# A change to a kernel

A Trainium2 kernel in Tile. Each change is traced through the code before it is run; then its result is given, and at the end why.

## The inputs

From the reference program:

~~~python
D_MODEL = 1024
BATCH = 1
SEQ = 256
DEPTH = 1
GRID_W = 64
CTX_LEN = 256
HGRN_HEADS = 4
HGRN_DK = 128
HGRN_DV = 128
HGRN_W = HGRN_HEADS * HGRN_DK
GLA_HEADS = 4
GLA_DK = 64
GLA_DV = 128
GLA_WK = GLA_HEADS * GLA_DK
GLA_WV = GLA_HEADS * GLA_DV
GLA_GATE_RANK = 16
GLA_GATE_NORMALIZER = 16.0
CHUNK = 64
IN_SIZES = (HGRN_W, HGRN_W, HGRN_W, HGRN_W, HGRN_W,
            GLA_WK, GLA_WK, GLA_WV, GLA_GATE_RANK, GLA_GATE_RANK, GLA_WV,
            D_MODEL, D_MODEL)
IN_DIM = sum(IN_SIZES)
N_EXPERTS = 32
TOP_K = 4
D_EXPERT = 1024
SWIGLU_LIMIT = 7.0
SWIGLU_ALPHA = 1.702
MOE_BLOCK = 256
NORM_EPS = 1e-6
kernel_name = "hybrid_hgrn2_gla_moe_prefix_dit"
_drawn_inputs = setup_inputs
def setup_inputs(seed: int = 0) -> dict:
    key = jax.random.key(seed)
    ks = jax.random.split(key, 27)
    nrm = lambda k, shape, s: jax.random.normal(k, shape, jnp.float32) * s
    gain = lambda k, shape: 1.0 + 0.02 * jax.random.normal(k, shape, jnp.float32)
    D, E, F = D_MODEL, N_EXPERTS, D_EXPERT
    return {
        "x": nrm(ks[0], (BATCH, SEQ, D), 1.0),
        "c": nrm(ks[1], (BATCH, D), 1.0),
        "ctx": nrm(ks[2], (BATCH, CTX_LEN, D), 1.0),
        "c_ctx": nrm(ks[3], (D,), 1.0),
        "w_ada": nrm(ks[4], (DEPTH, D, 6 * D), 0.5 * D ** -0.5),
        "b_ada": nrm(ks[5], (DEPTH, 6 * D), 0.01),
        "g_pre_mix": gain(ks[6], (DEPTH, D)),
        "g_post_mix": gain(ks[7], (DEPTH, D)),
        "g_pre_ffn": gain(ks[8], (DEPTH, D)),
        "g_post_ffn": gain(ks[9], (DEPTH, D)),
        "w_in": nrm(ks[10], (DEPTH, D, IN_DIM), D ** -0.5),
        "hgrn_lb": nrm(ks[11], (DEPTH + 1, 2, HGRN_W), 0.1),
        "hgrn_norm_w": gain(ks[12], (DEPTH, HGRN_DV)),
        "gla_gk_w2": nrm(ks[13], (DEPTH, 2, GLA_GATE_RANK, GLA_WK), GLA_GATE_RANK ** -0.5),
        "gla_gk_b": nrm(ks[14], (DEPTH, 2, GLA_WK), 0.1),
        "gla_norm_w": gain(ks[15], (DEPTH, GLA_DV)),
        "w_up_a": nrm(ks[16], (DEPTH, HGRN_W, D), HGRN_W ** -0.5),
        "w_up_b": nrm(ks[17], (DEPTH, GLA_WV, D), GLA_WV ** -0.5),
        "w_o": nrm(ks[18], (DEPTH, D, D), D ** -0.5),
        "w_router": nrm(ks[19], (DEPTH, D, E), D ** -0.5),
        "b_router": nrm(ks[20], (DEPTH, E), 0.01),
        "w_gate": nrm(ks[21], (DEPTH, E, D, F), D ** -0.5),
        "b_gate": nrm(ks[22], (DEPTH, E, F), 0.01),
        "w_up": nrm(ks[23], (DEPTH, E, D, F), D ** -0.5),
        "b_up": nrm(ks[24], (DEPTH, E, F), 0.01),
        "w_down": nrm(ks[25], (DEPTH, E, F, D), F ** -0.5),
        "b_down": nrm(ks[26], (DEPTH, E, D), 0.01),
    }
def setup_inputs(seed=0):
    import zlib
    import numpy as np
    out = dict(_drawn_inputs(seed))
    spreads = {}
    factors = {'g_post_mix': 4.354,
     'g_post_ffn': 8.0,
     'hgrn_norm_w': 7.767,
     'gla_norm_w': 4.674,
     'b_router': 2.9,
     'b_gate': 8.0,
     'b_up': 8.0,
     'b_down': 8.0}
    for name, (base, spread) in spreads.items():
        noise = np.random.default_rng([zlib.crc32(name.encode()), seed]).standard_normal(out[name].shape)
        drawn = base * np.exp(spread * noise) if base else spread * noise
        out[name] = __import__('jax').numpy.asarray(drawn.astype(out[name].dtype))
    for name, factor in factors.items():
        out[name] = (out[name] * factor).astype(out[name].dtype)
    return out
~~~

## The kernel

This version passes the check below. Parts that the changes do not touch are left out, as marked.

~~~python
from contextlib import ExitStack
import concourse.bass as bass
import concourse.tile as tile
from concourse import mybir
from concourse.masks import make_identity
from concourse._compat import with_exitstack
F32 = mybir.dt.float32
F32R = mybir.dt.float32r
I32 = mybir.dt.int32
BF16 = mybir.dt.bfloat16
U32 = mybir.dt.uint32
AF = mybir.ActivationFunctionType
ALU = mybir.AluOpType
AX = mybir.AxisListType
ENG = mybir.EngineType
PSUM = bass.MemoryType.PSUM
P = 128
D = 1024
KT = D // P
L = 256
T = 512
NB = T // P
EPS = 1e-6
NE = 32
SLOTS = 64
NG = 2
UNIT = 2048
URGENT = 2000
RING_A = 4
RING_B = 8
RING_C = 4
RING_X = 2
RING_D = 2
REST = 12
ROWS_ACT = 4
BLOCKS = (0, 2, 1, 3)
C_ZB, C_IA, C_OGA, C_QB, C_VB, C_R, C_OGB, C_MGA, C_MGB = (
# ... lines 38 to 47 left out
):
    nc = tc.nc
    dbg = dbg or (lambda name, ap: None)
    def bcast_row(ap, n):
        return bass.AP(tensor=ap.tensor, offset=ap.offset, ap=[[0, P], [1, n]])
    def mm(o, a, b, start, stop):
        nc.tensor.matmul(o, lhsT=a, rhs=b, start=start, stop=stop, skip_group_check=True)
    def mm3(o, a, b, start, stop):
        mm(o, a[0], b[0], start, False)
        mm(o, a[0], b[1], False, False)
        mm(o, a[1], b[0], False, stop)
    def tr(o, i, n=P):
        nc.tensor.transpose(o, i, ident[:n, :n])
    const = ctx.enter_context(tc.tile_pool(name="const", bufs=1, side="left"))
    rings = [ctx.enter_context(tc.tile_pool(name="ring_a", bufs=RING_A, side="left"))]
    slots = [0] * RING_A
    scan_ctx = ExitStack()
    scan = scan_ctx.enter_context(tc.tile_pool(name="scan", bufs=1, side="left"))
    mix_ctx, mid_ctx = ExitStack(), ExitStack()
    mix = mix_ctx.enter_context(tc.tile_pool(name="mix", bufs=1, side="right"))
    mid = mid_ctx.enter_context(tc.tile_pool(name="mid", bufs=1, side="right"))
    ps_ctx = ExitStack()
    pb = ps_ctx.enter_context(tc.tile_pool(name="pb", bufs=3, space=PSUM))
    px = ps_ctx.enter_context(tc.tile_pool(name="px", bufs=2, space=PSUM))
    psc = ps_ctx.enter_context(tc.tile_pool(name="psc", bufs=1, space=PSUM))
    po = ps_ctx.enter_context(tc.tile_pool(name="po", bufs=2, space=PSUM))
    stream = []
    loaded = {}
    at = {"load": 0, "take": 0, "done": 0, "turn": 0, "bank": 0}
    def cols(key, w, c0, n=256):
        stream.append((key, w[:, c0:c0 + n].rearrange("(kt p) n -> p kt n", p=P)))
    def rows_(key, w, k0, n):
        stream.append((key, w[k0 * P:(k0 + n) * P, :].rearrange("(kt p) n -> p kt n", p=P)))
    def load_more():
        while at["load"] < min(at["done"] + len(slots), len(stream)):
            key, src = stream[at["load"]]
            pool = rings[slots[at["turn"] % len(slots)]]
            at["turn"] += 1
            t = pool.tile([P, UNIT], F32, name="wt")
            v = t.rearrange("p (k n) -> p k n", k=src.shape[1])
            nc.sync.dma_start(v, src)
            loaded[key] = v
            at["load"] += 1
    def ring(name, n):
        return ctx.enter_context(tc.tile_pool(name=name, bufs=n, side="left", reuse_waits="tile"))
    def grow(pool, n):
        rings.append(pool)
        slots[:] = [len(rings) - 1] * n + slots[at["turn"] % len(slots):] + slots[:at["turn"] % len(slots)]
        at["turn"] = 0
    def take(key, hold=False):
        assert stream[at["take"]][0] == key, (stream[at["take"]][0], key)
        if not hold:
            at["done"] = at["take"]
        load_more()
        at["take"] += 1
        return loaded.pop(key)
    def both(name, w, c0):
        for h in range(2):
            cols(f"{name}{h}", w, c0 + 256 * h)
    def ada_col(j, h):
        cols(f"ada{j}{h}", w_ada[0], 512 * j + 256 * h)
    later = [(j, h) for j in (6, 7, 8, 9, 4, 5, 10, 11) for h in range(2)]
    spread = {}
    def unit(name, h, w, c0, ada=0):
        cols(f"{name}{h}", w, c0 + 256 * h)
        spread[f"{name}{h}"] = [later.pop(0) for _ in range(min(ada, len(later)))]
        for j, i in spread[f"{name}{h}"]:
            ada_col(j, i)
# ... lines 116 to 119 left out
    for nm, c0, n in (("zb", C_ZB, 2), ("ia", C_IA, 2), ("qkb", C_QB, 1), ("vb", C_VB, 2), ("oga", C_OGA, 1),
                      ("ogb", C_OGB, 0), ("mga0", C_MGA, 0), ("mga1", C_MGA + 512, 0), ("mgb0", C_MGB, 0),
                      ("mgb1", C_MGB + 512, 0)):
        for h in range(2):
            unit(nm, h, w_in[0], c0, n)
    for nm, w in (("upa", w_up_a), ("upb", w_up_b)):
        for h in range(2):
            cols(f"{nm}{h}", w[0], 512 * h, 512)
    for h in range(4):
        cols(f"wo{h}", w_o[0], 256 * h)
    def expert_units(nm, e):
        w = {"g": w_gate, "u": w_up, "d": w_down}[nm]
        for k in range(4):
            if nm == "d" and e == NE - 1:
                cols(f"{nm}{e}{k}", w[0, e], 256 * BLOCKS[k])
            else:
                rows_(f"{nm}{e}{k}", w[0, e], 2 * k, 2)
# ... lines 137 to 145 left out
    x_sb = mid.tile([P, 2, D], F32, name="v_a")
    ctx_sb = mid.tile([P, 2, D], F32, name="v_b")
# ... lines 148 to 150 left out
    rows = scan.tile([116, P], F32, name="rows")
# ... lines 152 to 157 left out
    ident = const.tile([P, P], F32, name="ident")
    make_identity(nc, ident)
    ones = scan.tile([P, P], F32, name="ones")
    nc.vector.memset(ones, 1.0)
    half = const.tile([P, 8], F32, name="half")
    nc.vector.memset(half, -0.5)
    mask_f = scan.tile([P, P], F32, name="mask_f")
    mask_b = scan.tile([P, P], F32, name="mask_b")
# ... lines 166 to 169 left out
    iota_s = const.tile([P, SLOTS], F32, name="iota_s")
    nc.gpsimd.iota(iota_s, pattern=[[1, SLOTS]], base=0, channel_multiplier=0,
                   allow_small_or_imprecise_dtypes=True)
    iota_e = iota_s[:, :NE]
    ones_h = const.tile([P, P], BF16, name="ones_h")
    nc.vector.memset(ones_h, 1.0)
    before_h = const.tile([P, P], BF16, name="before_h")
    nc.gpsimd.affine_select(out=before_h, in_=ones_h, pattern=[[1, P]], compare_op=ALU.is_ge, fill=0.0,
                            base=-1, channel_multiplier=-1)
    sel2 = const.tile([P, 2], F32, name="sel2")
# ... lines 180 to 182 left out
    rmask = scan.tile([P, T], F32, name="rmask")
    nc.vector.memset(rmask, 1.0)
    nc.vector.memset(rmask.rearrange("p (b t) -> p b t", t=P)[:, :, 0:1], 0.0)
    pm = [scan.tile([P, 4, P], F32, name=f"pm{d}") for d in range(2)]
    for d in range(2):
        nc.gpsimd.memset(pm[d], 0.0)
    def rsqrt_mean(dst, ss, n):
        nc.vector.tensor_scalar(dst, ss, 1.0 / n, EPS, op0=ALU.mult, op1=ALU.add)
        nc.gpsimd.tensor_tensor(dst, dst, half[:, :dst.shape[1]], op=ALU.pow)
    par_ps = px.tile([P, 4, P], F32, name="px")
    tr(par_ps[:, 0, 0:116], rows, 116)
    par = const.tile([P, 116], F32, name="par")
# ... lines 195 to 198 left out
    cst = scan.tile([P, KT, 32], F32, name="cst")
    nc.gpsimd.memset(cst, 0.0)
    csig = scan.tile([P, 16], F32, name="csig")
# ... lines 202 to 207 left out
    c_silu = const.tile([P, KT], F32, name="c_silu")
    nc.vector.tensor_copy(c_silu, cst[:, :, 0])
    one = const.tile([P, 1], F32, name="one")
    nc.vector.memset(one, 1.0)
    xn_t = [scan.tile([P, KT // 2, T], F32, name=nm) for nm in ("lf", "cum")]
    for i in range(4):
        src = (x_sb if i < 2 else ctx_sb)[:, i % 2]
        xn = scan.tile([P, D], F32, name=("kt20", "kt21", "qt0", "qt1")[i])
        ss = scan.tile([P, 1], F32, name="ss", bufs=4)
        nc.scalar.activation(scan.tile([P, D], F32, name=f"sp{i % 2}"), src, AF.Square, accum_out=ss)
        rs = scan.tile([P, 1], F32, name="rs", bufs=4)
        rsqrt_mean(rs, ss, D)
        nc.vector.tensor_scalar(xn, src, rs, None, op0=ALU.mult)
        for g in range(2):
            pt = px.tile([P, 4, P], F32, name="px")
# ... lines 223 to 229 left out
    mod = const.tile([P, 48, 2], F32, name="mod")
    def ada_rows(j, h):
        w = take(f"ada{j}{h}")
        ps = px.tile([P, 512], F32, name="px")
        for k in range(KT):
            g = 32 * (k % 4)
            mm(ps[g:g + 32, 0:256], cst[:, k, :], w[:, k, :], k < 4, k >= 4)
        ar = mix.tile([P, 256], F32, name="ar", bufs=2)
        nc.scalar.copy(ar, ps[:, 0:256])
        return ar
    def ada_cols(j, h):
        ar = ada_rows(j, h)
        pc = px.tile([P, 4, P], F32, name="px")
        for cc in range(2):
            mm(pc[:, cc, 0:2], ar[:, cc * P:(cc + 1) * P], sel2, True, True)
        s = slice(4 * j + 2 * h, 4 * j + 2 * h + 2)
        nc.vector.tensor_tensor(mod[:, s, :], pc[:, 0:2, 0:2], bada_t[:, s].unsqueeze(2).to_broadcast([P, 2, 2]),
                                op=ALU.add)
    def gate_rows(i, ps, dst):
        gc = const.tile([P, KT], F32, name="gc", bufs=2)
        nc.vector.tensor_mul(gc, mod[:, 16 + 24 * i:24 + 24 * i, 0], gains[:, i])
        for g in range(2):
            pg = ps()
            for k in range(4):
                mm(pg[:, k * P:(k + 1) * P], gc[:, 4 * g + k:4 * g + k + 1].to_broadcast([P, P]), ident, True, True)
            nc.scalar.copy(dst[:, g * 512:(g + 1) * 512], pg)
    unfinished = []
    def finish_ada():
        while unfinished:
            j, h, part = unfinished.pop(0)
            pc = px.tile([P, 4, P], F32, name="px")
            for cc in range(2):
                mm(pc[:, 0, cc:cc + 1], part[:, cc * P:(cc + 1) * P], one, True, True)
            s = slice(4 * j + 2 * h, 4 * j + 2 * h + 2)
            nc.vector.tensor_add(mod[:, s, 0], pc[:, 0, 0:2], bada_t[:, s])
    def between(key):
        finish_ada()
        for j, h in spread[key]:
            w = take(f"ada{j}{h}")
            part = mix.tile([P, 256], F32, name="ar", bufs=2)
            nc.vector.tensor_scalar(part, w[:, 0], c_silu[:, 0:1], None, op0=ALU.mult)
            for k in range(1, KT):
                nc.vector.scalar_tensor_tensor(part, w[:, k], c_silu[:, k:k + 1], part, op0=ALU.mult, op1=ALU.add)
            unfinished.append((j, h, part))
    def split(src):
        kk, n = src.shape[1:]
        pairs = []
        with tc.high_priority(offset=URGENT):
            for k0 in range(0, kk, kk // 2):
                hi, lo = (mix.tile([P, kk // 2, n], F32R, name=nm, bufs=3) for nm in ("whi", "wlo"))
                s = src[:, k0:k0 + kk // 2]
                nc.scalar.copy(hi, s)
                nc.vector.tensor_sub(lo, s, hi.bitcast(F32))
                pairs += [(hi[:, k], lo[:, k]) for k in range(kk // 2)]
        return pairs
    a1 = scan.tile([P, KT, 2], F32, name="a1")
    h_hi = [(mix, mid)[s].tile([P, KT, L], F32R, name=f"h_hi{s}") for s in range(2)]
    h_lo = [(mix, mid)[s].tile([P, KT, L], F32R, name=f"h_lo{s}") for s in range(2)]
    acc_z = [pb.tile([P, 512], F32, name="pb") for _ in range(3)] + [psc.tile([P, 512], F32, name="psc")]
    acc_q = [po.tile([P, 512], F32, name="po") for _ in range(2)]
    def ada_next(i):
        for j in (i // 2, 2 + i // 2):
            ada_cols(j, i % 2)
# ... lines 293 to 318 left out
    lmax = scan.tile([P, 8], F32, name="lmax")
    nc.vector.tensor_max(lmax, lbv[:, 0], lbv[:, 1])
    lexp = scan.tile([P, 2, 8], F32, name="lexp")
    nc.vector.tensor_sub(lexp, lbv, lmax.unsqueeze(1).to_broadcast([P, 2, 8]))
    nc.scalar.activation(lexp, lexp, AF.Exp)
    lsum = scan.tile([P, 8], F32, name="lsum")
    nc.vector.tensor_add(lsum, lexp[:, 0], lexp[:, 1])
    nc.vector.reciprocal(lsum, lsum)
    lb = scan.tile([P, 8], F32, name="lb")
    oml = scan.tile([P, 8], F32, name="oml")
    nc.vector.tensor_mul(lb, lexp[:, 0], lsum)
    nc.vector.tensor_scalar(oml, lb, -1.0, 1.0, op0=ALU.mult, op1=ALU.add)
    def proj_t(key, both_streams, evac):
        w = split(take(key))
        n = 2 if both_streams else 1
        for m in range(2):
            ps = pb.tile([P, 512], F32, name="pb")
# ... lines 336 to 343 left out
    def proj_m(key, ntok, evac):
        w = split(take(key))
        for t in range(ntok):
            ps = pb.tile([P, 512], F32, name="pb")
            o = ps[:, :256]
            s = slice((t % 2) * P, (t % 2 + 1) * P)
            for k in range(KT):
                mm3(o, (h_hi[t // 2][:, k, s], h_lo[t // 2][:, k, s]), w[k], k == 0, k == KT - 1)
            with tc.high_priority(offset=URGENT):
                evac(t, o)
        between(key)
    def decays(d, lf, n, kt, kk, q_t, esc, kscale):
        cum = scan.tile([P, 4, T], F32, name="cum")
# ... lines 357 to 365 left out
        tot = scan.tile([P, 4, NB], F32, name="tot")[:, :n]
        ref = scan.tile([P, 4, NB], F32, name="ref")[:, :n]
        wx = scan.tile([P, 3, n], F32, name="wx")
# ... lines 369 to 391 left out
        qt = scan.tile([P, n, L], F32, name=f"qt{d}" if n == 4 else "qt2")
        nc.scalar.activation(qt, cum[:, :n, 0:L], AF.Exp, scale=-esc)
        nc.scalar.activation(cum[:, :n], cum[:, :n], AF.Exp, scale=esc)
        ws = scan.tile([P, 3, n], F32, name=f"ws{n}{d}")
# ... lines 396 to 405 left out
        qz = scan.tile([P, 2, 2, L], F32, name=("q_a", "qz1")[d])
# ... lines 407 to 411 left out
    q_a = scan.tile([P, 4, L], F32, name="q_a")
    br_a = []
    for d in range(2):
        sp = scan.tile([P, 4, T], F32, name=f"sp{d}")
        lf = scan.tile([P, 4, T], F32, name="lf")
        def evac_z(g, o):
            nc.scalar.activation(sp[:, g], o, AF.Sigmoid, scale=-1.0)
            nc.scalar.activation(lf[:, g], o, AF.Sigmoid)
# ... lines 420 to 433 left out
    v_a = mid.tile([P, NB, 512], F32, name="v_a")
    for h in range(2):
        proj_m(f"ia{h}", NB, lambda t, o: nc.scalar.copy(v_a[:, t, h * 256:(h + 1) * 256], o))
    def states(br, n, v):
        gw = 4 // n
        m = P // gw
        res = []
        for d in range(2):
            kt, _, ws = br[d]
            first, second = (0, 1) if d == 0 else (1, 0)
            def keys_t(b):
                pt = px.tile([P, 4, P], F32, name="px")
                for g in range(n):
                    tr(pt[:, g], kt[:, g, b * P:(b + 1) * P])
                ks = scan.tile([P, 4, P], F32, name="ks", bufs=2)
                nc.scalar.copy(ks[:, :n], pt[:, :n])
                return ks
            def outer(blocks):
                kss = [keys_t(b) for b in blocks]
                p_ = px.tile([P, 4, P], F32, name="px")
                for g in range(n):
                    for i, b in enumerate(blocks):
                        for hh in range(gw):
                            hs = slice(m * hh, m * hh + m)
                            h = g * gw + hh
                            mm(p_[hs, g, :], kss[i][:, g, hs], v[:, b, h * P:(h + 1) * P],
                               i == 0, i == len(blocks) - 1)
                return p_[:, :n]
            def wb(i):
                return ws[:, i].unsqueeze(2).to_broadcast([P, n, P])
            sc_ = outer((2, 3))
            s1 = scan.tile([P, n, P], F32, name=f"s1{d}")
            s2 = scan.tile([P, n, P], F32, name=f"s2{d}")
# ... lines 467 to 469 left out
            t_ = scan.tile([P, n, P], F32, name="ks", bufs=2)
# ... lines 471 to 474 left out
    def outputs(br, n, v, st, b):
        gw = 4 // n
        o = po.tile([P, 4, P], F32, name="po")
        ts_ = slice(b * P, (b + 1) * P)
        for d in range(2):
            kt, qt, _ = br[d]
            sc_ = psc.tile([P, 4, P], F32, name="psc")
# ... lines 482 to 492 left out
    def gates(nm, nw):
        g_ = mid.tile([P, 2, 512], F32, name="og")
        nwb = scan.tile([P, P], F32, name="nw", bufs=2)
        nc.scalar.dma_start(nwb, bcast_row(nw[0], P))
        for h in range(2):
            def evac(t, o):
                s = g_[:, t, h * 256:(h + 1) * 256]
                nc.scalar.activation(s, o, AF.Sigmoid)
                nc.vector.tensor_mul(s, s, o)
                s = s.rearrange("p (h v) -> p h v", v=P)
                nc.gpsimd.tensor_tensor(s, s, nwb.unsqueeze(1).to_broadcast([P, 2, P]), op=ALU.mult)
            proj_m(f"{nm}{h}", 2, evac)
        return g_
    def readout(hl, o, b, gate):
        sq = scan.tile([P, 4, P], F32, name="ks", bufs=2)
        nc.scalar.activation(sq, o, AF.Square)
        ss = scan.tile([P, 4], F32, name="ss4", bufs=2)
        nc.vector.tensor_reduce(ss, sq, axis=AX.X, op=ALU.add)
        rs = scan.tile([P, 4], F32, name="rs4", bufs=2)
        rsqrt_mean(rs, ss, P)
        y = scan.tile([P, 4, P], F32, name="ks", bufs=2)
        nc.vector.tensor_tensor(y, o, rs.unsqueeze(2).to_broadcast([P, 4, P]), op=ALU.mult)
        nc.vector.tensor_tensor(y, y, gate[:, b].rearrange("p (h v) -> p h v", v=P), op=ALU.mult)
        pt = px.tile([P, 4, P], F32, name="px")
# ... lines 517 to 522 left out
    q_b = scan.tile([P, 2, L], F32, name="q_b")
    k_b = scan.tile([P, 2, T], F32, name="k_b")
    proj_t("qkb0", False, lambda m, o: nc.scalar.activation(q_b[:, m], o, AF.Copy, scale=0.125))
    proj_t("qkb1", True, lambda m, o: nc.scalar.copy(k_b[:, m], o))
    w_r = scan.tile([P, KT * 32], F32, name="w_r").rearrange("p (k n) -> p k n", k=KT)
    nc.scalar.dma_start(w_r, w_in[0, :, C_R:C_R + 32].rearrange("(kt p) n -> p kt n", p=P))
    w2 = scan.tile([P, 512], F32, name="w2").rearrange("p (d n) -> p d n", d=2)
# ... lines 530 to 533 left out
    ps = pb.tile([P, 512], F32, name="pb")
# ... lines 535 to 541 left out
    r_t = scan.tile([P, T], F32, name="r_t")
    nc.scalar.copy(r_t, ps)
    br_b = []
    for d in range(2):
        al = scan.tile([P, 4, T], F32, name="lf")
        ab = scan.tile([P, 4, T], F32, name="cum")
        for g in range(2):
            ps = pb.tile([P, 512], F32, name="pb")
# ... lines 550 to 555 left out
        kt2 = scan.tile([P, 2, T], F32, name=f"kt2{d}")
        br_b.append(decays(d, al, 2, kt2, k_b, q_b, 1.0 / 16.0, None))
    v_b = mid.tile([P, NB, 512], F32, name="v_b")
# ... lines 559 to 561 left out
    y_a = mid.tile([P, 2, 4, L], F32R, name="h_hi1")
# ... lines 563 to 567 left out
    y_b = mid.tile([P, 2, 4, L], F32R, name="h_lo1")
# ... lines 569 to 572 left out
    late = ctx.enter_context(tc.tile_pool(name="late", bufs=1, side="left"))
    ring_x = ring("ring_x", RING_X)
    scratch, x_again = (ring_x.tile([P, UNIT], F32, name="wt") for _ in range(RING_X))
    used = [0]
    def part(*shape):
        n = 1
        for d in shape:
            n *= d
        used[0] += n
        v = scratch[:, used[0] - n:used[0]]
        if len(shape) == 2:
            return v.rearrange("p (a b) -> p a b", a=shape[0])
        if len(shape) == 3:
            return v.rearrange("p (a b c) -> p a b c", a=shape[0], b=shape[1])
        return v
# ... lines 588 to 596 left out
    for bsrc in (b_gate, b_up):
        brow = mix.tile([P, 2, P], F32, name="ar", bufs=2)
# ... lines 599 to 601 left out
    for nm, brow in zip(("bg", "bu"), brows):
        bt = late.tile([P, 256], F32, name=nm)
        pt = px.tile([P, 4, P], F32, name="px")
# ... lines 605 to 608 left out
    def merge_gate(nm, name):
        dst = mid.tile([P, KT, L], F32, name=name)
        for n in range(2):
            for h in range(2):
                def evac(m, o):
                    nc.scalar.activation(dst[:, 4 * n + 2 * h + m], o, AF.Sigmoid)
                proj_t(f"{nm}{n}{h}", False, evac)
        return dst
    mga = merge_gate("mga", "v_a")
    mgb = merge_gate("mgb", "v_b")
    a2 = late.tile([P, KT], F32, name="a2")
# ... lines 620 to 622 left out
    gate_rows(0, lambda: pb.tile([P, 512], F32, name="pb"), gt1)
    pl = psc.tile([P, 4, P], F32, name="psc")
# ... lines 625 to 627 left out
    nc.vector.tensor_tensor(wr, wr, a2.unsqueeze(2).to_broadcast([P, KT, NE]), op=ALU.mult)
    def logits(pl, src, n):
        pt = px.tile([P, 2, 2, P], F32, name="px")
        for k in range(2):
            for t in range(2):
                tr(pt[:, k, t], src[:, t, (2 * n + k) * P:(2 * n + k + 1) * P])
        tt = mix.tile([P, 2, 2, P], F32, name="tt")
        nc.scalar.copy(tt[:, 0], pt[:, 0])
        nc.vector.tensor_copy(tt[:, 1], pt[:, 1])
        for k in range(2):
            for t in range(2):
                mm(pl[:, t, :NE], tt[:, k, t], wr[:, 2 * n + k], n + k + t == 0, n + k + t == 5)
    pl = psc.tile([P, 4, P], F32, name="psc")
# ... lines 641 to 643 left out
    for t in range(2):
        sq = mix.tile([P, D], F32, name="whi", bufs=3)
# ... lines 646 to 648 left out
    m_hi = mix.tile([P, KT, L], F32R, name="h_hi0")
    m_lo = mix.tile([P, KT, L], F32R, name="h_lo0")
    for i, (mg, y) in enumerate(((mga, y_a), (mgb, y_b))):
        for n in range(2):
            w = split(take(f"up{'ab'[i]}{n}"))
            for m in range(4):
                ps = pb.tile([P, 512], F32, name="pb")
# ... lines 656 to 668 left out
    mo = xn2 = late.tile([P, 2, D], F32, name="xn2")
    sums = part(3, 2, 4)
    pl = psc.tile([P, 4, P], F32, name="psc")
    for n in range(4):
        w = split(take(f"wo{n}"))
        nn = slice(n * 256, (n + 1) * 256)
        for t in range(2):
            ps = pb.tile([P, 512], F32, name="pb")
# ... lines 677 to 680 left out
            with tc.high_priority(offset=URGENT):
                nc.vector.tensor_mul(mo[:, t, nn], o, gt1[:, nn])
                sq = mix.tile([P, 256], F32, name="ar", bufs=2)
                nc.scalar.activation(sq, o, AF.Square, accum_out=sums[:, 0, t, n:n + 1])
                sq = mix.tile([P, 256], F32, name="ar", bufs=2)
                nc.scalar.activation(sq, mo[:, t, nn], AF.Square, accum_out=sums[:, 1, t, n:n + 1])
                sq = mix.tile([P, 256], F32, name="ar", bufs=2)
# ... lines 688 to 694 left out
    rs = const.tile([P, 2], F32, name="rs2", bufs=2)
    rsqrt_mean(rs, ssum[:, 0], D)
    rs2 = const.tile([P, 2], F32, name="rs2", bufs=2)
# ... lines 698 to 705 left out
    lg = late.tile([P, 2, NE], F32, name="lg")
# ... lines 707 to 711 left out
    top = late.tile([P, 2, 8], F32, name="top")
    idx = mix.tile([P, 2, 8], U32, name="idx")
# ... lines 714 to 716 left out
    idf = mix.tile([P, 2, 4], F32, name="idf")
    nc.vector.tensor_copy(idf, idx[:, :, 0:4])
    hit = mix.tile([P, 8, NE], F32, name="ar", bufs=2)
# ... lines 720 to 722 left out
    sel = late.tile([P, 2, NE], BF16, name="sel")
    with nc.allow_low_precision("zeros and ones"):
        nc.vector.tensor_reduce(sel, hit.rearrange("p (t k) e -> p t e k", k=4), axis=AX.X, op=ALU.add)
    pp = psc.tile([P, 4, P], F32, name="psc")
# ... lines 727 to 731 left out
    pos = late.tile([P, 2, NE], F32, name="pos")
    nc.vector.scalar_tensor_tensor(pos, pp[:, 0:2, :NE], 1000.0, sel, op0=ALU.add, op1=ALU.mult)
    nc.vector.tensor_scalar(pos, pos, -1000.0, None, op0=ALU.add)
    s_first = late.tile([P, 2, NG, SLOTS], F32, name="s_first")
    for t in range(2):
        nc.vector.tensor_tensor(s_first[:, t], iota_s.unsqueeze(1).to_broadcast([P, NG, SLOTS]),
                                pos[:, t, 0:NG].unsqueeze(2).to_broadcast([P, NG, SLOTS]), op=ALU.is_equal)
    n_tok = late.tile([1, NE], F32, name="n_tok")
    nc.vector.tensor_copy(n_tok, pp[0:1, 2, :NE])
    dbg("pos", pos)
    ps_ctx.close()
    mix_ctx.close()
    ctx.enter_context(tc.manual_schedule())
    moe = ctx.enter_context(tc.tile_pool(name="moe", bufs=1, side="right"))
    qa = ctx.enter_context(tc.tile_pool(name="qa", bufs=1, space=PSUM))
    q_ = ctx.enter_context(tc.tile_pool(name="q_", bufs=1, space=PSUM))
    qx = ctx.enter_context(tc.tile_pool(name="qx", bufs=1, space=PSUM))
    qt_ = ctx.enter_context(tc.tile_pool(name="qt_", bufs=1, space=PSUM))
    grow(ring_x, RING_X)
    grow(ring("ring_d", RING_D), RING_D)
    load_more()
    acc = [[qa.tile([P, 512], F32, name=f"acc{t}{q}") for q in range(2)] for t in range(2)]
    def one_hot(e0, n, off, ns, tag):
        s = moe.tile([P, 2, n, SLOTS], F32, name="oh" + tag, bufs=1 if tag else 2)[:, :, :, :ns]
        for t in range(2):
            src = pos[:, t, e0:e0 + n]
            if off:
                sh = moe.tile([P, n], F32, name="shp" + tag, bufs=2)
                nc.vector.tensor_scalar(sh, src, float(-off), None, op0=ALU.add)
                src = sh
            nc.vector.tensor_tensor(s[:, t], iota_s[:, :ns].unsqueeze(1).to_broadcast([P, n, ns]),
                                    src.unsqueeze(2).to_broadcast([P, n, ns]), op=ALU.is_equal)
        return s
    def bank(turn=True):
        at["bank"] ^= turn
        return q_.tile([P, 512], F32, name=f"q{int(at['bank'])}")
    def gather(xt, s, r, pg):
        n, ns = s.shape[2:]
        pg = pg.rearrange("p (k n s) -> p k n s", k=4, n=NG)[:, :, :n, :ns]
        for j in range(4):
            k = 4 * r + j
            for t in range(2):
                mm(pg[:, j], xn2[:, t, k * P:(k + 1) * P], s[:, t], t == 0, t == 1)
        for j in range(4):
            k = 4 * r + j
            nc.scalar.activation(xt[:, k], pg[:, j], AF.Identity, scale=a2[:, k:k + 1], bias=sh2[:, k:k + 1])
    have = {}
    def held(key):
        if key not in have:
            have[key] = take(key, hold=True)
        return have[key]
    def values(ap, lo, hi, more_engines=()):
        return {en: nc.values_load(ap, engines=(en,), min_val=lo, max_val=hi,
                                   skip_runtime_bounds_check_because="made of comparisons")
                for en in (ENG.PE, ENG.Activation, ENG.DVE) + more_engines}
    def released():
        at["done"] = at["take"]
        load_more()
    def products(ps, x_, nm, e, ns, wts, between=None):
# ... lines 791 to 793 left out
        if nm == "d" and (ns < SLOTS or e == NE - 1):
            m = SLOTS // ns
            for j in range(8):
                q, h, k0 = (j // 4, j // 2 % 2, j % 2 * 4) if e == NE - 1 else (j % 2, 0, j // 2 * 2)
                w = wts(f"{nm}{e}{BLOCKS.index(j // 2) if e == NE - 1 else j // 2}")
                for k in range(k0, k0 + (4 if e == NE - 1 else 2)):
                    g = slice((q * m + k % m) * ns, (q * m + k % m + 1) * ns)
                    if e == NE - 1:
                        mm(ps[g, h * 256:(h + 1) * 256], x_(k), w[:, k], k < m, k >= KT - m)
                    else:
                        mm(ps[g], x_(k), w[:, k % 2, q * 512:(q + 1) * 512], k < m, k >= KT - m)
            return
        for j in range(4):
            w = wts(f"{nm}{e}{j}")
            for k in range(2 * j, 2 * j + 2):
                for q in range(P // ns):
                    mm(ps[q * ns:(q + 1) * ns, :n], x_(k), w[:, k % 2, q * n:(q + 1) * n], k == 0, k == KT - 1)
            if f"{nm}{e}" in ("g0", "u0"):
                released()
            if j == 1 and between:
                between()
    def hidden(i, xt, e, wts, dst, tag="", between=None):
        ns = xt.shape[2]
        ps = bank(not tag)
        products(ps, lambda k: xt[:, k], "gu"[i], e, ns, wts, between)
        dst = dst()[:, :D * ns // P]
        nc.scalar.copy(dst, ps[:, :D * ns // P])
        return dst
    def turned(v, i, e):
        c = v.shape[1] // P
        q = KT // c
        pt = qt_.tile([P, 4, P], F32, name="qt_")[:, :c]
        for cc in range(c):
            tr(pt[:, cc], v[:, cc * P:(cc + 1) * P])
        b = bias_t[i].rearrange("p (e q c) -> p e c q", q=q, c=c)[:, e]
        nc.vector.tensor_tensor(v.rearrange("p (c q s) -> p c q s", c=c, q=q),
                                pt.rearrange("p c (q s) -> p c q s", q=q),
                                b.unsqueeze(3).to_broadcast([P, c, q, P // q]), op=ALU.add)
    def short():
        return moe.tile([P, 512], F32, name="short")
    def gate(g, e):
        turned(g, 0, e)
        nc.vector.tensor_scalar(g, g, 7.0, None, op0=ALU.min)
        sg = short()[:, :g.shape[1]]
        nc.scalar.activation(sg, g, AF.Sigmoid, scale=1.702)
        nc.vector.tensor_mul(g, g, sg)
    def up(dst, u, g, e):
        turned(u, 1, e)
        nc.vector.tensor_scalar(u, u, 7.0, -7.0, op0=ALU.min, op1=ALU.max)
        nc.vector.scalar_tensor_tensor(dst, u, 1.0, g, op0=ALU.add, op1=ALU.mult)
    def turn_slots(s, e):
        ns = s.shape[2]
        pt = qx.tile([P, 512], F32, name="qx").rearrange("p (k s) -> p k s", k=4)
        for t in range(2):
            for q in range(P // ns):
                mm(pt[q * ns:(q + 1) * ns, t], s[:, t], ident, True, True)
        for t in range(2):
            for q in range(P // ns):
                mm(pt[q * ns:(q + 1) * ns, 2, 0:1], s[:, t], wgt[:, t, e:e + 1], t == 0, t == 1)
        return pt
    def slots_first(s, e, tag="", exact=True):
        pt = turn_slots(s, e)
        st = moe.tile([P, 2, P], F32 if tag else F32R, name="st" + tag)
        nc.scalar.copy(st, pt[:, 0:2])
        ws = moe.tile([P, 1], F32, name="ws" + tag)
        nc.vector.tensor_copy(ws, pt[:, 2, 0:1])
        return st, ws
    def down(act, e, wts, ws, tag="", between=None):
        n = act.shape[1]
        py = bank(not tag)
        a = act.rearrange("p (c q s) -> p c q s", c=n // P, q=D // n)
        products(py, lambda k: a[:, k % (n // P), k // (n // P)], "d", e, P * n // D, wts, between)
        ws = ws()
        if tag:
            y = short()
            nc.scalar.activation(y, py, AF.Copy, scale=ws[:, 0:1])
            return [y]
        y = moe.tile([P, 2, 512], F32R, name="y")
        hi, lo = y[:, 0], y[:, 1]
        nc.scalar.activation(hi, py, AF.Copy, scale=ws[:, 0:1])
        nc.vector.scalar_tensor_tensor(lo, py, ws[:, 0:1], hi.bitcast(F32), op0=ALU.mult, op1=ALU.subtract)
        return [hi, lo]
    def scatter(ys, st):
        for t in range(2):
            for y in ys:
                for q in range(2):
                    r = slice(q * SLOTS, (q + 1) * SLOTS)
                    mm(acc[t][q], st[r, t], y[r], False, True)
    g_more = [moe.tile([P, 512], F32, name=f"g_more{i}") for i in range(2)]
    x_more = moe.tile([P, KT, 1, SLOTS], F32, name="x_more")
    def overflow(x_, step):
        e = x_.e
        if e == 0:
            return
        for arm in tc.Switch(x_.tiles, 3, hint=f"o{e}{step}"):
            if arm == 0:
                continue
            ns = SLOTS // 2 if arm == 1 else SLOTS
            g = g_more[e % 2][:, :D * ns // P]
            xt = x_more[:, :, :, :ns]
            if step != 1:
                s = one_hot(e, 1, SLOTS, ns, "o")
            if step == 2:
                st, ws = slots_first(s[:, :, 0], e, "o")
                scatter(down(g, e, held, lambda: ws, "o"), st)
                continue
            if step == 0:
                for r in range(2):
                    gather(xt, s, r, qx.tile([P, 512], F32, name="qx") if r else bank(False))
            if step == 0:
                gate(hidden(0, xt[:, :, 0], e, held, lambda: g, "o"), e)
            else:
                up(g, hidden(1, xt[:, :, 0], e, held, short, "o"), g, e)
    def all_the_rest(g):
        v = values(rest, 0, 1, (ENG.SP,))
        src = dict(g=w_gate, u=w_up, d=w_down)
        buf = moe.tile([P, 2, 512], F32R, name="y").rearrange("p a n -> p (a n)").bitcast(F32)
        def again(ps, x_, nm, e):
            for k in range(KT):
                nc.sync.dma_start(buf, src[nm][0, e, k * P:(k + 1) * P, :])
                for q in range(2):
                    mm(ps[q * SLOTS:(q + 1) * SLOTS], x_(k), buf[:, q * 512:(q + 1) * 512], k == 0, k == KT - 1)
        for arm in tc.Switch(v, 2):
            if arm == 0:
                continue
            for e in range(NE):
                for off in range(2 * SLOTS if e else SLOTS, L, SLOTS):
                    s = one_hot(e, 1, off, SLOTS, "o")
                    st, ws = slots_first(s[:, :, 0], e, "o")
                    for r in range(2):
                        gather(x_more, s, r, qx.tile([P, 512], F32, name="qx"))
                    gate(hidden(0, x_more[:, :, 0], e, again, lambda: g, "o"), e)
                    up(g, hidden(1, x_more[:, :, 0], e, again, short, "o"), g, e)
                    scatter(down(g, e, again, lambda: ws, "o"), st)
    s4, xt4 = s_first, moe.tile([P, KT, NG, SLOTS], F32, name="xt", bufs=2)
    for r in range(2):
        gather(xt4, s4, r, qx.tile([P, 512], F32, name="qx") if r else bank(False))
# ... lines 931 to 933 left out
    more = late.tile([1, NE], I32, name="more")
    more_f = late.tile([1, 2, NE], F32, name="more_f")
    rest = late.tile([1, 1], I32, name="rest")
    for i, n in enumerate((SLOTS, 3 * SLOTS // 2)):
        nc.vector.tensor_scalar(more_f[:, i], n_tok, float(n), None, op0=ALU.is_gt)
    nc.vector.tensor_add(more, more_f[:, 0], more_f[:, 1])
    nc.vector.tensor_scalar(more_f[:, 0, 1:], n_tok[:, 1:], float(2 * SLOTS), None, op0=ALU.is_gt)
    nc.vector.tensor_reduce(rest, more_f[:, 0], axis=AX.X, op=ALU.max)
    rs2_inv = const.tile([P, 2], F32, name="rs2_inv")
    nc.vector.reciprocal(rs2_inv, rs2)
    wgt = late.tile([P, 2, NE], F32, name="wgt")
    wsum = late.tile([P, 2], F32, name="wsum")
    nc.vector.tensor_tensor(wgt, lg, top[:, :, 0:1].to_broadcast([P, 2, NE]), op=ALU.subtract)
    nc.scalar.activation(wgt, wgt, AF.Exp)
    nc.vector.tensor_mul(wgt, wgt, sel)
    nc.vector.tensor_reduce(wsum, wgt, axis=AX.X, op=ALU.add)
    nc.vector.reciprocal(wsum, wsum)
    nc.vector.tensor_tensor(wgt, wgt, wsum.unsqueeze(2).to_broadcast([P, 2, NE]), op=ALU.mult)
    dbg("wgt", wgt)
    wt_t = x_more.rearrange("p k n s -> p (k n s)")[:NE, 0:2 * P].rearrange("p (t n) -> p t n", t=2)
    def turn_weights():
        pt = qt_.tile([P, 4, P], F32, name="qt_")
        for t in range(2):
            tr(pt[:NE, t], wgt[:, t])
        nc.vector.tensor_copy(wt_t, pt[:NE, 0:2])
    def start_acc():
        for t in range(2):
            for h in range(2):
                mm(acc[t][h], wt_t[:, t], bd[h], True, True)
    def expect(x_, step):
        if x_ and x_.e:
            tc.switch_hint(x_.tiles, 3, label=f"o{x_.e}{step}")
    class Expert:
        pass
    def new(name):
        return lambda: moe.tile([P, 512], F32, name=name)
    last = None
    for e in range(NE):
        cur = Expert()
        cur.e = e
        i = e % NG
        if i == 0 and e:
            s4, xt4 = ahead
        cur.s, xt = s4[:, :, i], xt4[:, :, i]
        if e:
            cur.tiles = values(more[0:1, e:e + 1], 0, 2)
        def before_gate():
            expect(cur, 0)
            if last:
                up(last.u, last.u, last.g, last.e)
            else:
                turn_weights()
        cur.g = hidden(0, xt, e, held, new("g"), between=before_gate)
        def after_gate():
            expect(last, 2)
            last.st, last.ws = slots_first(last.s, last.e)
            gate(cur.g, cur.e)
        def after_down():
            expect(cur, 1)
            if last:
                scatter(last.y, last.st)
            else:
                gate(cur.g, cur.e)
            if e + NG - i < NE:
                if i == 0:
                    ahead.append(moe.tile([P, KT, NG, SLOTS], F32, name="xt", bufs=2))
                gather(ahead[1], ahead[0], i, qx.tile([P, 512], F32, name="qx"))
            elif i == 0:
                gate_rows(1, lambda: qx.tile([P, 512], F32, name="qx"), gt2)
# ... lines 1003 to 1006 left out
        if e == NE - 2:
            gt2 = moe.tile([P, D], F32, name="xt", bufs=2)
        overflow(cur, 0)
        released()
        if last:
            last.y = down(last.u, last.e, held, lambda: last.ws, between=after_gate)
            overflow(last, 2)
            released()
        if i == 0 and e + NG < NE:
            ahead = [one_hot(e + NG, NG, 0, SLOTS, "")]
        cur.u = hidden(1, xt, e, held, new("u"), between=after_down)
        overflow(cur, 1)
        released()
        if e == REST:
            all_the_rest(g_more[1 - e % 2])
        last = cur
    st = late.tile([P, 2, NG, SLOTS], F32, name="s_first").rearrange("p t e s -> p t (e s)")
    ws = const.tile([P, 1], F32, name="ws")
    def after_last_gate():
        after_gate()
        pt = turn_slots(cur.s, e)
        nc.scalar.copy(st, pt[:, 0:2])
        nc.vector.tensor_copy(ws, pt[:, 2, 0:1])
    cur.u = hidden(1, xt, e, held, lambda: moe.tile([P, D], F32, name="xt", bufs=2), between=after_last_gate)
    overflow(cur, 0)
    x1 = xn2
    for t in range(2):
        nc.gpsimd.tensor_scalar(x1[:, t], xn2[:, t], rs2_inv[:, t:t + 1], None, op0=ALU.mult)
    overflow(cur, 1)
    released()
    def after_up():
        up(cur.u, cur.u, cur.g, cur.e)
    last.y = down(last.u, last.e, held, lambda: last.ws, between=after_up)
    w = [held(f"d{e}{n}") for n in range(4)]
    overflow(last, 2)
    overflow(cur, 2)
    ss = const.tile([P, 2, 4], F32, name="ss4")
    rs = const.tile([P, 2], F32, name="rs2", bufs=2)
    res = rings[slots[at["turn"] % len(slots)]].tile([P, 2, D], F32, name="wt")
    a = cur.u.rearrange("p (c q s) -> p c q s", c=4, q=2)
    def add_last(n, y):
        nn = slice(256 * n, 256 * (n + 1))
        sums = [acc[t][n // 2][:, 256 * (n % 2):256 * (n % 2 + 1)] for t in range(2)]
        for t in range(2):
            mm(sums[t], st[:, t], y, False, True)
        sg = short()
        for t in range(2):
            sq = sg[:, 256 * t:256 * (t + 1)]
            nc.scalar.activation(sq, sums[t], AF.Square, accum_out=ss[:, t, n:n + 1])
            nc.vector.tensor_mul(res[:, 1 - t, nn], sums[1 - t], gt2[:, nn])
    before = None
    for i, n in enumerate(BLOCKS):
# ... lines 1059 to 1062 left out
        y = moe.tile([P, 512], F32, name="g")[:, 256 * (i % 2):256 * (i % 2 + 1)]
# ... lines 1064 to 1068 left out
        before = n, y
# ... lines 1070 to 1078 left out
_INS = ["x", "c", "ctx", "c_ctx", "w_ada", "b_ada", "g_pre_mix", "g_post_mix", "g_pre_ffn", "g_post_ffn",
        "w_in", "hgrn_lb", "hgrn_norm_w", "gla_gk_w2", "gla_gk_b", "gla_norm_w", "w_up_a", "w_up_b", "w_o",
        "w_router", "b_router", "w_gate", "b_gate", "w_up", "b_up", "w_down", "b_down"]
def kernel(**inputs):
# ... lines 1083 to 1089 left out
    for name in _INS:
        a = _np.ascontiguousarray(inputs[name])
        arrays[f"in_{name}_dram"] = a
        args.append(nc.dram_tensor(f"in_{name}_dram", a.shape, _mybir.dt.from_np(a.dtype),
                                   kind="ExternalInput").ap())
    args.append(nc.dram_tensor("out_0_dram", (1, 256, 1024), _mybir.dt.float32, kind="ExternalOutput").ap())
# ... lines 1096 to 1100 left out
~~~

## The check

Each version is built for the chip and then run in the instruction-level simulator with its race detector on. The run must end, and the outputs must be finite and agree with the reference within bounds. A version can fail by a data race, a semaphore race, a deadlock, NaN or inf, wrong values, a read of memory that it has not written, or a refusal by the build. The simulator fills memory that was never written with NaN and refuses most reads of bytes that still belong to an earlier tile. Tile gives a tile its slot at its first write; tiles of one tag take their slots in the order in which the code first writes them, while other ready work may be reordered; a deadlock over slots is found when the kernel is built.

## Change 1, to the kernel above

~~~diff
--- before.py
+++ after.py
@@ -23,6 +23,7 @@
 EPS = 1e-6
 NE = 32
 SLOTS = 64
+BASE = 32
 NG = 2
 UNIT = 2048
 URGENT = 2000
@@ -732,10 +733,10 @@
     pos = late.tile([P, 2, NE], F32, name="pos")
     nc.vector.scalar_tensor_tensor(pos, pp[:, 0:2, :NE], 1000.0, sel, op0=ALU.add, op1=ALU.mult)
     nc.vector.tensor_scalar(pos, pos, -1000.0, None, op0=ALU.add)
-    s_first = late.tile([P, 2, NG, SLOTS], F32, name="s_first")
+    s_first = late.tile([P, 4 * SLOTS], F32, name="s_first")[:, :2 * NG * BASE].rearrange("p (t e s) -> p t e s", t=2, e=NG)
     for t in range(2):
-        nc.vector.tensor_tensor(s_first[:, t], iota_s.unsqueeze(1).to_broadcast([P, NG, SLOTS]),
-                                pos[:, t, 0:NG].unsqueeze(2).to_broadcast([P, NG, SLOTS]), op=ALU.is_equal)
+        nc.vector.tensor_tensor(s_first[:, t], iota_s[:, :BASE].unsqueeze(1).to_broadcast([P, NG, BASE]),
+                                pos[:, t, 0:NG].unsqueeze(2).to_broadcast([P, NG, BASE]), op=ALU.is_equal)
     n_tok = late.tile([1, NE], F32, name="n_tok")
     nc.vector.tensor_copy(n_tok, pp[0:1, 2, :NE])
     dbg("pos", pos)
@@ -751,8 +752,11 @@
     grow(ring("ring_d", RING_D), RING_D)
     load_more()
     acc = [[qa.tile([P, 512], F32, name=f"acc{t}{q}") for q in range(2)] for t in range(2)]
+    def first(e):
+        return SLOTS if e == NE - 1 else BASE
     def one_hot(e0, n, off, ns, tag):
-        s = moe.tile([P, 2, n, SLOTS], F32, name="oh" + tag, bufs=1 if tag else 2)[:, :, :, :ns]
+        s = moe.tile([P, 2 * SLOTS], F32, name="oh" + tag, bufs=1 if tag else 2)[:, :2 * n * ns]
+        s = s.rearrange("p (t n s) -> p t n s", t=2, n=n)
         for t in range(2):
             src = pos[:, t, e0:e0 + n]
             if off:
@@ -767,7 +771,7 @@
         return q_.tile([P, 512], F32, name=f"q{int(at['bank'])}")
     def gather(xt, s, r, pg):
         n, ns = s.shape[2:]
-        pg = pg.rearrange("p (k n s) -> p k n s", k=4, n=NG)[:, :, :n, :ns]
+        pg = pg[:, :4 * n * ns].rearrange("p (k n s) -> p k n s", k=4, n=n)
         for j in range(4):
             k = 4 * r + j
             for t in range(2):
@@ -802,14 +806,14 @@
                         mm(ps[g, h * 256:(h + 1) * 256], x_(k), w[:, k], k < m, k >= KT - m)
                     else:
                         mm(ps[g], x_(k), w[:, k % 2, q * 512:(q + 1) * 512], k < m, k >= KT - m)
+                if j == 3 and between:
+                    between()
             return
         for j in range(4):
             w = wts(f"{nm}{e}{j}")
             for k in range(2 * j, 2 * j + 2):
                 for q in range(P // ns):
                     mm(ps[q * ns:(q + 1) * ns, :n], x_(k), w[:, k % 2, q * n:(q + 1) * n], k == 0, k == KT - 1)
-            if f"{nm}{e}" in ("g0", "u0"):
-                released()
             if j == 1 and between:
                 between()
     def hidden(i, xt, e, wts, dst, tag="", between=None):
@@ -883,8 +887,6 @@
     x_more = moe.tile([P, KT, 1, SLOTS], F32, name="x_more")
     def overflow(x_, step):
         e = x_.e
-        if e == 0:
-            return
         for arm in tc.Switch(x_.tiles, 3, hint=f"o{e}{step}"):
             if arm == 0:
                 continue
@@ -892,7 +894,7 @@
             g = g_more[e % 2][:, :D * ns // P]
             xt = x_more[:, :, :, :ns]
             if step != 1:
-                s = one_hot(e, 1, SLOTS, ns, "o")
+                s = one_hot(e, 1, first(e), ns, "o")
             if step == 2:
                 st, ws = slots_first(s[:, :, 0], e, "o")
                 scatter(down(g, e, held, lambda: ws, "o"), st)
@@ -917,7 +919,7 @@
             if arm == 0:
                 continue
             for e in range(NE):
-                for off in range(2 * SLOTS if e else SLOTS, L, SLOTS):
+                for off in range(first(e) + SLOTS, L, SLOTS):
                     s = one_hot(e, 1, off, SLOTS, "o")
                     st, ws = slots_first(s[:, :, 0], e, "o")
                     for r in range(2):
@@ -925,7 +927,7 @@
                     gate(hidden(0, x_more[:, :, 0], e, again, lambda: g, "o"), e)
                     up(g, hidden(1, x_more[:, :, 0], e, again, short, "o"), g, e)
                     scatter(down(g, e, again, lambda: ws, "o"), st)
-    s4, xt4 = s_first, moe.tile([P, KT, NG, SLOTS], F32, name="xt", bufs=2)
+    s4, xt4 = s_first, moe.tile([P, KT, NG, BASE], F32, name="xt", bufs=2)
     for r in range(2):
         gather(xt4, s4, r, qx.tile([P, 512], F32, name="qx") if r else bank(False))
     bd = [g[:NE] for g in g_more]
@@ -934,10 +936,11 @@
     more = late.tile([1, NE], I32, name="more")
     more_f = late.tile([1, 2, NE], F32, name="more_f")
     rest = late.tile([1, 1], I32, name="rest")
-    for i, n in enumerate((SLOTS, 3 * SLOTS // 2)):
+    nc.vector.tensor_scalar(n_tok[:, NE - 1:], n_tok[:, NE - 1:], float(first(0) - first(NE - 1)), None, op0=ALU.add)
+    for i, n in enumerate((BASE, BASE + SLOTS // 2)):
         nc.vector.tensor_scalar(more_f[:, i], n_tok, float(n), None, op0=ALU.is_gt)
     nc.vector.tensor_add(more, more_f[:, 0], more_f[:, 1])
-    nc.vector.tensor_scalar(more_f[:, 0, 1:], n_tok[:, 1:], float(2 * SLOTS), None, op0=ALU.is_gt)
+    nc.vector.tensor_scalar(more_f[:, 0], n_tok, float(BASE + SLOTS), None, op0=ALU.is_gt)
     nc.vector.tensor_reduce(rest, more_f[:, 0], axis=AX.X, op=ALU.max)
     rs2_inv = const.tile([P, 2], F32, name="rs2_inv")
     nc.vector.reciprocal(rs2_inv, rs2)
@@ -961,12 +964,17 @@
             for h in range(2):
                 mm(acc[t][h], wt_t[:, t], bd[h], True, True)
     def expect(x_, step):
-        if x_ and x_.e:
+        if x_:
             tc.switch_hint(x_.tiles, 3, label=f"o{x_.e}{step}")
     class Expert:
         pass
     def new(name):
-        return lambda: moe.tile([P, 512], F32, name=name)
+        return lambda: moe.tile([P, D * BASE // P], F32, name=name)
+    def spare():
+        assert at["load"] == len(stream)
+        t = rings[slots[at["turn"] % len(slots)]].tile([P, UNIT], F32, name="wt")
+        at["turn"] += 1
+        return t
     last = None
     for e in range(NE):
         cur = Expert()
@@ -974,16 +982,18 @@
         i = e % NG
         if i == 0 and e:
             s4, xt4 = ahead
-        cur.s, xt = s4[:, :, i], xt4[:, :, i]
-        if e:
-            cur.tiles = values(more[0:1, e:e + 1], 0, 2)
+        if e < NE - 1:
+            cur.s, xt = s4[:, :, i], xt4[:, :, i]
+        else:
+            cur.s, xt = s_last[:, :, 0], xt_last[:, :, 0]
+        cur.tiles = values(more[0:1, e:e + 1], 0, 2)
         def before_gate():
             expect(cur, 0)
             if last:
                 up(last.u, last.u, last.g, last.e)
             else:
                 turn_weights()
-        cur.g = hidden(0, xt, e, held, new("g"), between=before_gate)
+        cur.g = hidden(0, xt, e, held, new("g") if e < NE - 1 else lambda: g_last, between=before_gate)
         def after_gate():
             expect(last, 2)
             last.st, last.ws = slots_first(last.s, last.e)
@@ -996,16 +1006,16 @@
                 gate(cur.g, cur.e)
             if e + NG - i < NE:
                 if i == 0:
-                    ahead.append(moe.tile([P, KT, NG, SLOTS], F32, name="xt", bufs=2))
+                    ahead.append(moe.tile([P, KT, NG, BASE], F32, name="xt", bufs=2)[:, :, :ahead[0].shape[2]])
                 gather(ahead[1], ahead[0], i, qx.tile([P, 512], F32, name="qx"))
             elif i == 0:
+                for r in range(2):
+                    gather(xt_last, s_last, r, qx.tile([P, 512], F32, name="qx"))
                 gate_rows(1, lambda: qx.tile([P, 512], F32, name="qx"), gt2)
             if not last:
                 start_acc()
         if e == NE - 1:
             break
-        if e == NE - 2:
-            gt2 = moe.tile([P, D], F32, name="xt", bufs=2)
         overflow(cur, 0)
         released()
         if last:
@@ -1013,21 +1023,26 @@
             overflow(last, 2)
             released()
         if i == 0 and e + NG < NE:
-            ahead = [one_hot(e + NG, NG, 0, SLOTS, "")]
+            ahead = [one_hot(e + NG, min(NG, NE - 1 - e - NG), 0, BASE, "")]
+        if e == NE - 2:
+            s_last = one_hot(NE - 1, 1, 0, SLOTS, "")
+            last_t = spare()
+            gt2, g_last = last_t[:, :D], last_t[:, D:D + 512]
+            xt_last = last_t[:, D + 512:].rearrange("p (k n s) -> p k n s", k=KT, n=1)
         cur.u = hidden(1, xt, e, held, new("u"), between=after_down)
         overflow(cur, 1)
         released()
         if e == REST:
             all_the_rest(g_more[1 - e % 2])
         last = cur
-    st = late.tile([P, 2, NG, SLOTS], F32, name="s_first").rearrange("p t e s -> p t (e s)")
+    st = late.tile([P, 4 * SLOTS], F32, name="s_first").rearrange("p (t n) -> p t n", t=2)
     ws = const.tile([P, 1], F32, name="ws")
     def after_last_gate():
         after_gate()
         pt = turn_slots(cur.s, e)
         nc.scalar.copy(st, pt[:, 0:2])
         nc.vector.tensor_copy(ws, pt[:, 2, 0:1])
-    cur.u = hidden(1, xt, e, held, lambda: moe.tile([P, D], F32, name="xt", bufs=2), between=after_last_gate)
+    cur.u = hidden(1, xt, e, held, lambda: moe.tile([P, 512], F32, name="xt", bufs=2), between=after_last_gate)
     overflow(cur, 0)
     x1 = xn2
     for t in range(2):
@@ -1042,7 +1057,7 @@
     overflow(cur, 2)
     ss = const.tile([P, 2, 4], F32, name="ss4")
     rs = const.tile([P, 2], F32, name="rs2", bufs=2)
-    res = rings[slots[at["turn"] % len(slots)]].tile([P, 2, D], F32, name="wt")
+    res = spare().rearrange("p (t n) -> p t n", t=2)
     a = cur.u.rearrange("p (c q s) -> p c q s", c=4, q=2)
     def add_last(n, y):
         nn = slice(256 * n, 256 * (n + 1))
~~~

### Trace

1. The hunks in order.
   - `BASE = 32` is added beside `SLOTS = 64`.
   - `s_first` becomes a 256-float tile viewed as `[P, 2, 2, 32]`.
   - `first(e)` is added, and `one_hot` now packs tag `oh` into 128 floats.
   - `gather` packs its PSUM view.
   - `products` calls `between` at `j == 3` in its down branch. The `released()` per unit for `g0`/`u0` goes.
   - `overflow` loses `if e == 0: return` and uses the offset `first(e)`. `all_the_rest` uses `first(e) + SLOTS`.
   - `xt4` shrinks. `n_tok[31]` is shifted by `32 - 64`, and the thresholds become 32, 64 and 96.
   - `new` makes 256-float tiles. `spare()` takes a ring slot.
   - Expert 0 gets `tiles`. Expert 31 uses `s_last`, `xt_last`, `g_last`. `gt2` moves from tag `xt` into `last_t = spare()` at e = 30.
   - `st`, the last `u` and `res` are re-expressed.

2. Does 32-slot work fit the matmul shapes? In `hidden`, `P // ns` = 4 and the result has `D * ns // P` = 256 columns. Four outputs at partitions 0, 32, 64 and 96 lie in four quadrants, so each `k == 0` start clears only its own quadrant's bits, as the Trainium skill's PSUM page states. `turned` gets c = 2, q = 4, and feature q*256 + cc*128 + p matches `"p (e q c) -> p e c q"`. `dst()[:, :256]` fits `new`.

3. Is the down product summed correctly? n = 256 gives ns = 32, m = 2, and `g` = (q*2 + k%2)*32. Even and odd k land in separate quadrants, with `start` at k = 0 and 1. `turn_slots` repeats the one-hot four times, and `scatter` contracts `r` of 64 partitions, which adds both parities. `a[:, k % 2, k // 2]` is 32 wide. The added call at `j == 3` runs `after_gate` for each regular down in the expert loop. Without it `last.ws` would be missing, since `lambda: last.ws` is read after `products`.

4. Token coverage: expert e < 31 has 32 base slots, then arm 1 for counts 33 to 64, and arm 2 above 64, with the rest above 96. Expert 31 is shifted by -32, so 64, 96 and 128 are its true limits. These agree with `first(e)` and its 64 overflow slots.

5. One-hot and gather for the last experts: at e = 28, `min(2, 32 - 1 - 30)` = 1, so `ahead` holds expert 30 only, and `ahead[1]` is cut to one expert. e = 28 gathers r = 0 and e = 29 gathers r = 1. `s_last` at e = 30 is the next `oh` tile and needs the slot of experts 28/29. The last use of that slot, `slots_first(last.s, 29)`, runs in `down` just above. That tag closes.

6. Do the removed `released()` calls starve the ring? Expert 0 holds four gate units. The preceding non-held `take` of `wo3` leaves `done` at `wo3`, so at least seven further units are loaded even with eight slots. No starvation.

7. What does the removed early return for e = 0 protect? `bd = [g[:NE] for g in g_more]` and `wt_t = x_more...` live in the overflow buffers. `turn_weights()` writes `wt_t` in `before_gate`. Now `overflow(cur, 0)` at e = 0 may gather into `x_more` and write `g_more[0]`. Only afterwards does `after_down` of the up product call `start_acc()`, which reads `wt_t` and `bd[0]`. If expert 0 has more than 32 tokens (the mean is 256*4/32 = 32), the bias term uses gathered activations as weights. That gives finite, wrong values, conditional on the routing.

8. `spare()` at e = 30: does the assertion `at["load"] == len(stream)` hold? Expert units taken by then: g0 to g30 = 124, u0 to u29 = 120, d0 to d29 = 120, together 364 of 32*12 = 384. The preceding `released()` sets `done` there, so `load` is min(364 + len(slots), 384). The constants are `RING_A` 4, `RING_B` 8, `RING_C` 4, `RING_X` 2 and `RING_D` 2, a sum of 20. The `grow` calls for rings b and c stand in lines left out. With 20 slots, `load` reaches exactly 384 and the assertion holds. With fewer it would fail in the build.

9. Which slot is free for `last_t` then? The outstanding units are u30 (4), g31 (4), u31 (4), d30 (4) and d31 (4), which is 20 tiles in 20 slots. No slot is empty. The turn points at the slot of unit 364, which is `u30` unit 0. More than 20 slots would need other constants than those in step 8, whose sum is 20.

10. When is `last_t` first written? At e = 30, i = 0, `after_down` runs after j = 1 of the up product: `gather(xt_last, s_last, r, qx.tile(...))`, whose ScalarE activation writes `xt_last`. By then the main product has read `u300` and `u301`. Is `u300` finished?
   - `overflow(cur, 1)` follows the whole `hidden` call, and its arms call `hidden(1, ..., held, ...)`.
   - `held("u300")` returns the same tile from `have`, so `u300` has further readers after that first write.
   - `u302` and `u303` have not even been read by the main product, and the other 16 tiles belong to later phases.
   - So whichever slot of the ring is chosen, its tile has readers later in the program.

11. Can those readers run first? The section is under `tc.manual_schedule()`, so the order is as written. The activation waits for release of `u300`, which waits for TensorE reads inside `overflow(cur, 1)`. The second gather takes the single-buffer `qx` again, so its matmuls wait for the first gather's activation, and TensorE cannot reach `overflow`. ScalarE's later work, the copy of `cur.u` included, is also behind the blocked activation. The cycle holds whichever arm would be taken at run time, since accessors are recorded for every traced arm.

12. Did the earlier version avoid this? Its `gt2` used tag `xt`, whose older tile was dead. Its `res` was taken after u31, when only the eight d30/d31 units were live. The new `res = spare()` comes equally late and closes. The early spare differs: it is asked for at the one point where all 20 units are in flight.

13. Weighing: the slot cycle at e = 30 is independent of data and appears when the kernel is built. The overwrite of `wt_t` and `bd` in step 7 depends on expert 0's count and could show only in a run. The forecast is a deadlock over the ring slot. The remaining uncertainty is the ring total, set in lines left out.

Verdict before the run: it deadlocks (chance of passing: 8 in 100).

### Result

The version deadlocked.

~~~text
DeadlockException: Deadlock detected!
Tile qx_35079 (needed by I-35080, InstMatmult from kernel.py::55) is waiting for a slot of tag 'qx' (without tag= or offset=, a tile's tag is its name) of pool 'qx' (bufs=1); all of that tag's slots are held by qx_35066.
Tile wt_35016 (needed by I-35075, InstActivation from kernel.py::781) is waiting for a slot of tag 'wt' (without tag= or offset=, a tile's tag is its name) of pool 'ring_b' (bufs=8); all of that tag's slots are held by wt_34277, wt_34279, wt_34281, wt_34835, wt_35005, wt_35007, wt_35009, wt_35011.
If the tiles on a line above must be live at the same time, raise bufs= for their tag or give some of them another tag.
  line 1111, in kernel: with _tile.TileContext(nc) as tc:
~~~

## Trying a fix

Steps 9 to 11 found it: `wt_35016` is `last_t`, needed by the gather activation I-35075; all eight `ring_b` slots are held. `qx_35079`, for I-35080, waits on `qx_35066`. The three tiles need room outside the ring. Step 7's overwrite is mended too.

~~~diff
--- before.py
+++ after.py
@@ -994,5 +994,5 @@
             else:
                 turn_weights()
-        cur.g = hidden(0, xt, e, held, new("g") if e < NE - 1 else lambda: g_last, between=before_gate)
+        cur.g = hidden(0, xt, e, held, new("g") if e < NE - 1 else lambda: moe.tile([P, 512], F32, name="g"), between=before_gate)
         def after_gate():
             expect(last, 2)
@@ -1013,8 +1013,8 @@
                     gather(xt_last, s_last, r, qx.tile([P, 512], F32, name="qx"))
                 gate_rows(1, lambda: qx.tile([P, 512], F32, name="qx"), gt2)
-            if not last:
-                start_acc()
         if e == NE - 1:
             break
+        if not last:
+            start_acc()
         overflow(cur, 0)
         released()
@@ -1027,7 +1027,6 @@
         if e == NE - 2:
             s_last = one_hot(NE - 1, 1, 0, SLOTS, "")
-            last_t = spare()
-            gt2, g_last = last_t[:, :D], last_t[:, D:D + 512]
-            xt_last = last_t[:, D + 512:].rearrange("p (k n s) -> p k n s", k=KT, n=1)
+            gt2 = moe.tile([P, D], F32, name="gt2")
+            xt_last = moe.tile([P, KT, 1, SLOTS], F32, name="xt", bufs=2)
         cur.u = hidden(1, xt, e, held, new("u"), between=after_down)
         overflow(cur, 1)
~~~

`xt_last` takes the dead `xt` slot of experts 28 and 29. `g_last` returns to tag `g`, already 512 floats for the final `y`. `gt2` costs 4 KiB per partition, while `xt`, `oh` and `u` gave up 6 KiB, so space should suffice. `start_acc` now reads `wt_t` and `bd` before expert 0's overflow can overwrite them. The risk left is a fault after e = 30 that the deadlock hid; it weighs little. Chance of passing: 83 in 100.

The patched version passed the check.

The pass confirms that the ring cycle is gone and the tiles fit. It does not prove the `start_acc()` hunk, which no run tested alone, and the patched version was not run on a chip. The patch cures the fault. It gives up `last_t` as a borrowed ring slot and 4 KiB of the space saved. Not all three tiles needed room outside the ring: `g_last` is first written after the product `g31`, when the `u30` units have no reader left, and `gt2` could be filled later, from a ring slot dead after `u31`. Neither was tried.

## Why change 1 failed

In `load_more`, up to `len(slots)` units are loaded beyond `at["done"]`, and Tile frees a ring tile's slot only after its last traced reader. The `assert` in `spare()` shows that no load is still to come, not that a loaded unit is dead. Under `tc.manual_schedule()` the readers that would free a slot stay behind the blocked write.

Before the change, `gt2` and the last `u` used tag `xt`, whose older tile was dead, `g` had its own tag, and only `res` took a ring slot, after `u31`.

Step 7 names a second fault, which the build's stop left untested. Its rule is that borrowed buffers must be read for the last time before their owner may write. Before the change, `if e == 0: return` gave `wt_t` and `bd` that protection; in the patched version `start_acc()` stands before `overflow(cur, 0)`.

On a chip. The build stops while the instructions are being ordered, so no program exists and nothing reaches a chip.

The trace in hindsight. The forecast was right, and by the real cause. Steps 9 to 11 decided it, resting on the count 364 + 20 = 384 in step 8. That count took the `grow` calls for rings b and c from left-out lines; the message confirms `bufs=8` for `ring_b` and that all eight slots were held. Step 12 overcounts what was live when the earlier version took `res`: the `down` of expert 30 and `overflow(last, 2)` stand before it, so at most the four `d31` units still had readers.

In the patched version `start_acc()` comes first, so the pass does not tell whether the tested input gives expert 0 more than 32 tokens, or what the old order would have done to the values.

To carry over. When a change takes a scratch tile from a prefetch ring, count the loaded units of the tile's own pool that still have readers at the tile's first write, overflow arms included, against that pool's slots. Check too whether the instructions that would free one are ordered behind that write.
